# A change to a kernel

A Trainium2 kernel in Tile. Each change is traced through the code before it is run; then its result is given, and at the end why.

## The inputs

From the reference program:

~~~python
D_MODEL = 1024
BATCH = 1
SEQ = 1024
DEPTH = 1
CHUNK = 64
LEFT_CHUNKS = 8
BAND = (LEFT_CHUNKS + 1) * CHUNK
ATT_HEADS = 8
ATT_HEAD_DIM = 64
ATT_WIDTH = ATT_HEADS * ATT_HEAD_DIM
MAX_REL_DIST = 128
SGU_CHUNK = 128
SGU_GROUPS = 4
SGU_WIDTH = 512
SGU_GROUP_DIM = SGU_WIDTH // SGU_GROUPS
N_BRANCHES = 2
IN_WIDTH = 3 * ATT_WIDTH + 2 * SGU_WIDTH + N_BRANCHES * D_MODEL
D_FF = -(-(8 * D_MODEL) // (3 * 256)) * 256
EPS = 1e-6
kernel_name = "hybrid_chunk_attn_sgu_block"
_first_inputs = setup_inputs
_narrow_inputs = setup_inputs
~~~

The reference program's inputs, by name, type and shape:

~~~text
x: float32 [1, 1024, 1024]
norm_mix: float32 [1, 1024]
w_in: float32 [1, 1024, 4608]
att_rel_bias: float32 [1, 8, 257]
sgu_norm_gain: float32 [1, 512]
sgu_norm_bias: float32 [1, 512]
sgu_w: float32 [1, 4, 128, 128]
sgu_b: float32 [1, 4, 128]
w_br_att: float32 [1, 512, 1024]
w_br_sgu: float32 [1, 512, 1024]
b_gate: float32 [1, 2, 1024]
w_out: float32 [1, 1024, 1024]
norm_ffn: float32 [1, 1024]
w_ffn_in: float32 [1, 1024, 5632]
w_ffn_out: float32 [1, 2816, 1024]
norm_final: float32 [1024]
~~~

## The kernel

This version passes the check below.

~~~python
from contextlib import ExitStack
import numpy as np
import concourse.bass as bass
import concourse.tile as tile
from concourse import mybir
from concourse._compat import with_exitstack
from concourse.masks import make_identity
F32 = mybir.dt.float32
F32R = mybir.dt.float32r
AF = mybir.ActivationFunctionType
OP = mybir.AluOpType
P = 128
D = 1024
S = 1024
KB = D // P
HALF = 512
NT = S // P
HEADS = 8
DH = 64
PAIRS = HEADS // 2
BANDT = 5
GROUPS = 4
DFF = 2816
FB = DFF // P
CHUNKS = ((0, 8), (8, 16), (16, 22))
EPS = 1e-6
NEG = -1e30
GELU_A = 0.044715
GELU_C = 0.7978845608028654
@with_exitstack
def encoder_block(ctx: ExitStack, tc: tile.TileContext, xT, w_in, w_v, w_vs, w_att, w_sgu, w_out,
                  w_ffn_in, w_ffn_out, rel, sgu_wT, sgu_rows, sgu_b, vecs, out):
    nc = tc.nc
    PSUM = bass.MemoryType.PSUM
    const = ctx.enter_context(tc.tile_pool(name="const", bufs=1))
    slots = ctx.enter_context(tc.tile_pool(name="slots", bufs=43))
    wpool = ctx.enter_context(tc.tile_pool(name="wpool", bufs=3))
    tmps = ctx.enter_context(tc.tile_pool(name="tmps", bufs=7))
    small = ctx.enter_context(tc.tile_pool(name="small", bufs=4))
    ps_d = ctx.enter_context(tc.tile_pool(name="ps_d", bufs=3, space=PSUM))
    ps_w = ctx.enter_context(tc.tile_pool(name="ps_w", bufs=1, space=PSUM))
    ctx.enter_context(tc.manual_schedule())
    def slot(name, shape=(P, S), dt=F32):
        return slots.tile(list(shape), dt, name=name, tag="slot")
    def tmp(name, shape=(P, HALF), dt=F32):
        return tmps.tile(list(shape), dt, name=name, tag="tmp")
    def dense_ps(name):
        return ps_d.tile([P, HALF], F32, name=name, tag="dense")
    def wide_ps(name, tag, shape=(P, S)):
        return ps_w.tile(list(shape), F32, name=name, tag=tag)
    units = []
    def block(name, src, cols, keep=None):
        units.append(dict(name=name, src=src, cols=cols, keep=keep))
        return units[-1]
    state = {"dma": 0, "split": 0}
    def dma_to(n):
        while state["dma"] < min(n, len(units)):
            u = units[state["dma"]]
            u["raw"] = wpool.tile([P, u["cols"]], F32, name=u["name"] + "_raw", tag="raw", bufs=2)
            nc.sync.dma_start(u["raw"], u["src"])
            state["dma"] += 1
    def split_to(n):
        while state["split"] < min(n, len(units)):
            u = units[state["split"]]
            dma_to(state["split"] + 1)
            for part in ("hi", "lo"):
                if u["keep"]:
                    u[part] = slot(u["name"] + part, (P, u["cols"]), F32R)
                else:
                    u[part] = wpool.tile([P, u["cols"]], F32R, name=u["name"] + part, tag=part)
            nc.scalar.copy(u["hi"], u["raw"])
            nc.gpsimd.tensor_tensor(out=u["lo"], in0=u["raw"], in1=u["hi"].bitcast(F32), op=OP.subtract)
            state["split"] += 1
    def begin(u):
        n = units.index(u)
        split_to(n + 1)
        dma_to(n + 4)
        split_to(n + 3)
    def split(dst, src, lo_engine=None):
        hi, lo = dst
        nc.scalar.copy(hi, src)
        (lo_engine or nc.gpsimd).tensor_tensor(out=lo, in0=src, in1=hi.bitcast(F32), op=OP.subtract)
    def passes(u, k, rhs):
        hi, lo = rhs
        wh, wl = u["hi"][:, k * P:(k + 1) * P], u["lo"][:, k * P:(k + 1) * P]
        return ((wh, hi), (wh, lo), (wl, hi))
    def half_unit(u, rhs, half, ps):
        kc = len(rhs)
        s = slice(half * HALF, (half + 1) * HALF)
        for k in range(kc):
            for i, (w, x) in enumerate(passes(u, k, rhs[k])):
                nc.tensor.matmul(ps, w, x[:, s], start=k == 0 and i == 0, stop=k == kc - 1 and i == 2)
                yield
    def dense(u, rhs, evac):
        begin(u)
        for half in range(2):
            ps = dense_ps(f"{u['name']}_{half}")
            yield from half_unit(u, rhs, half, ps)
            evac(half, slice(half * HALF, (half + 1) * HALF), ps)
    def drain(*gens):
        for g in gens:
            for _ in g:
                pass
    qw, kw, uw = {}, {}, {}
    for j in range(PAIRS):
        qw[j] = block(f"wq{j}", w_in[j], D)
        kw[j] = block(f"wk{j}", w_in[4 + j], D)
        if j == 0:
            vw = [block(f"wv{i}", w_v[i], D, keep=True) for i in range(4)]
    vsw = [block(f"wvs{i}", w_vs[i], D, keep=True) for i in range(4)]
    for g in range(GROUPS):
        uw[g] = block(f"wu{g}", w_in[8 + g], D)
    gw = {}
    bw = {}
    for b, wb in enumerate((w_att, w_sgu)):
        for j in range(KB):
            gw[b, j] = block(f"wg{b}_{j}", w_in[12 + 8 * b + j], D)
            bw[b, j] = block(f"wb{b}_{j}", wb[j], HALF)
    ow = [block(f"wo{j}", w_out[j], D) for j in range(KB)]
    fg, fu, fo = {}, {}, {}
    for c, (c0, c1) in enumerate(CHUNKS):
        for f in range(c0, c1):
            fg[f] = block(f"fg{f}", w_ffn_in[f], D)
            fu[f] = block(f"fu{f}", w_ffn_in[FB + f], D)
        for j in range(KB):
            fo[c, j] = block(f"fo{c}_{j}", w_ffn_out[c][j], (c1 - c0) * P, keep=c == len(CHUNKS) - 1)
    vec = const.tile([P, 40], F32, name="vec")
    nc.sync.dma_start(vec, vecs)
    g_mix, g_ffn, g_fin, b_gate = vec[:, 0:8], vec[:, 8:16], vec[:, 16:24], vec[:, 24:40]
    ident = const.tile([P, P], F32, name="ident")
    make_identity(nc, ident)
    ones = const.tile([P, 1], F32, name="ones")
    nc.gpsimd.memset(ones, 1.0)
    minus_half = const.tile([P, NT], F32, name="minus_half")
    nc.gpsimd.memset(minus_half, -0.5)
    def inverse_rms(name, ss, n):
        a = small.tile([P, n], F32, name=name + "_a", tag="rms_a")
        y = small.tile([P, n], F32, name=name + "_y", tag="rms_y")
        t = small.tile([P, n], F32, name=name + "_t", tag="rms_t")
        nc.vector.tensor_scalar(a, ss, 1.0 / D, EPS, op0=OP.mult, op1=OP.add)
        return newton(y, a, t)
    def newton(y, a, t):
        nc.gpsimd.tensor_tensor(out=y, in0=a, in1=minus_half[:, :a.shape[1]], op=OP.pow)
        nc.vector.tensor_tensor(out=t, in0=y, in1=y, op=OP.mult)
        nc.vector.tensor_tensor(out=t, in0=t, in1=a, op=OP.mult)
        nc.vector.tensor_scalar(t, t, -0.5, 1.5, op0=OP.mult, op1=OP.add)
        nc.vector.tensor_tensor(out=y, in0=y, in1=t, op=OP.mult)
        return y
    def sum_features(name, acc, n, tag="v"):
        ps = wide_ps(name, tag, (P, HALF if tag == "v" else S))
        for i in range(n):
            nc.tensor.matmul(ps[:, i:i + 1], acc[:, i * P:(i + 1) * P], ones, start=True, stop=True)
        return ps[:, :n]
    def spread(name, cols, dst, n, tag="t"):
        ps = wide_ps(name, tag)
        for i in range(n):
            nc.tensor.transpose(ps[:, i * P:(i + 1) * P], cols[:, i:i + 1].to_broadcast([P, P]), ident)
        nc.scalar.copy(dst, ps[:, :n * P])
    dma_to(2)
    xg = []
    acc = slot("acc")
    for k in range(KB):
        xk = slot(f"x{k}")
        nc.sync.dma_start(xk, xT[k * P:(k + 1) * P, :])
        hi, lo = slot(f"xh{k}", dt=F32R), slot(f"xl{k}", dt=F32R)
        nc.scalar.activation(hi, xk, AF.Copy, scale=g_mix[:, k:k + 1])
        nc.vector.scalar_tensor_tensor(lo, xk, g_mix[:, k:k + 1], hi.bitcast(F32), op0=OP.mult, op1=OP.subtract)
        xg.append((hi, lo))
        if k == 0:
            split_to(2)
            nc.scalar.activation(acc, xk, AF.Square)
        else:
            nc.scalar.activation(xk, xk, AF.Square)
            nc.vector.tensor_tensor(out=acc, in0=acc, in1=xk, op=OP.add)
    first = [dense_ps("q0a"), dense_ps("q0b"), dense_ps("k0a"), wide_ps("k0b", "v", (P, HALF))]
    for k in range(KB):
        for i, u in enumerate((qw[0], kw[0])):
            for n, (w, x) in enumerate(passes(u, k, xg[k])):
                for half in range(2):
                    nc.tensor.matmul(first[2 * i + half], w, x[:, half * HALF:(half + 1) * HALF],
                                     start=k == 0 and n == 0, stop=k == KB - 1 and n == 2)
    begin(qw[0])
    begin(kw[0])
    def project(ps, pieces, t):
        for k in range(KB):
            u, i = pieces[k // 2], k % 2
            wh, wl = (u[part][:, i * HALF:(i + 1) * HALF] for part in ("hi", "lo"))
            hi, lo = (x[:, t * P:(t + 1) * P] for x in xg[k])
            for n, (a, b) in enumerate(((hi, wh), (hi, wl), (lo, wh))):
                nc.tensor.matmul(ps, a, b, start=k == 0 and n == 0, stop=k == KB - 1 and n == 2)
                yield
    dma_to(6)
    split_to(6)
    v = [slot(f"v{i}", (P, 2, HALF)) for i in range(NT // 2)]
    rstd = slot("rstd")
    rstd_tok = None
    def head_operands(j):
        return {n: (slot(f"{n}h{j}", dt=F32R), slot(f"{n}l{j}", dt=F32R)) for n in "qk"}
    def head_evac(n, dst, scale):
        def evac(half, s, ps):
            t = tmp(f"{n}t")
            nc.vector.scalar_tensor_tensor(t, ps, scale, rstd[:, s], op0=OP.mult, op1=OP.mult)
            split([d[:, s] for d in dst], t)
        return evac
    qk = {0: head_operands(0)}
    for i in range(NT // 2):
        ps = wide_ps(f"v{i}", "st"[i % 2], (P, 2, HALF))
        for n in range(2):
            drain(project(ps[:, n], vw, 2 * i + n))
            if i == 0 and n == 0:
                rstd_tok = inverse_rms("rms1", sum_features("ss1", acc, NT, "t"), NT)
                keep_tok = const.tile([P, NT], F32, name="rstd_tok")
                nc.vector.tensor_copy(keep_tok, rstd_tok)
                rstd_tok = keep_tok
        if i == 0:
            spread("bc1", rstd_tok, rstd, NT)
            for n, scale, tiles in (("q", DH ** -0.5, first[:2]), ("k", 1.0, first[2:])):
                for half in range(2):
                    head_evac(n, qk[0][n], scale)(half, slice(half * HALF, (half + 1) * HALF), tiles[half])
        for n in range(2):
            t = 2 * i + n
            nc.scalar.activation(v[i][:, n], ps[:, n], AF.Copy, scale=rstd_tok[:, t:t + 1])
    att = [slot(f"att{i}", (P, 2, HALF)) for i in range(NT // 2)]
    biases = {}
    def load_bias(h):
        b = slot(f"bias{h}", (P, BANDT * P))
        nc.sync.dma_start(b[:, 3 * P:], rel[h])
        nc.gpsimd.tensor_copy(b[:, :3 * P], b[:, 3 * P:3 * P + 1].to_broadcast([P, 3 * P]))
        nc.gpsimd.memset(b[DH:, :64], NEG)
        nc.gpsimd.memset(b[:DH, BANDT * P - 64:], NEG)
        biases[h] = b
    steps = [(h, t) for h in range(HEADS) for t in range(NT)]
    live = {}
    def scores(i):
        h, t = steps[i]
        nb = min(t + 1, BANDT)
        w = nb * P
        k0 = (t + 1) * P - w
        r = slice((h % 2) * DH, (h % 2) * DH + DH)
        ops = qk[h // 2]
        parts = 2 if nb == BANDT else 1
        c = w // parts
        ps = wide_ps(f"s{i}", "s", (P, 2, HALF))
        for a in range(parts):
            qs, ks = slice(t * P, (t + 1) * P), slice(k0 + a * c, k0 + (a + 1) * c)
            for n, (x, y) in enumerate(((0, 0), (0, 1), (1, 0))):
                nc.tensor.matmul(ps[:, a, :c], ops["q"][x][r, qs], ops["k"][y][r, ks], start=n == 0, stop=n == 2)
        p = slot(f"p{i}", (P, BANDT * P))
        low = small.tile([P, 1], F32, name=f"low{i}", tag="low")
        tot = small.tile([P, 1], F32, name=f"tot{i}", tag="tot")
        inv = small.tile([P, 1], F32, name=f"inv{i}", tag="inv")
        bias = biases[h][:, BANDT * P - w:]
        nc.vector.tensor_tensor_reduce(
            out=p[:, :w].rearrange("p (a c) -> p a c", a=parts), in0=ps[:, :parts, :c],
            in1=bias.rearrange("p (a c) -> p a c", a=parts), scale=-1.0, scalar=3e38,
            op0=OP.add, op1=OP.min, accum_out=low)
        live[i] = dict(p=p, low=low, tot=tot, inv=inv, nb=nb)
    def exponents(i):
        e = live[i]
        w = e["nb"] * P
        nc.scalar.activation(e["p"][:, :w], e["p"][:, :w], AF.Exp, bias=e["low"], scale=-1.0, accum_out=e["tot"])
        nc.vector.reciprocal(e["inv"], e["tot"])
    def turn(i):
        e = live[i]
        ps = wide_ps(f"t{i}", "t")
        for b in range(e["nb"]):
            nc.tensor.transpose(ps[:, b * P:(b + 1) * P], e["p"][:, b * P:(b + 1) * P], ident)
        e["pt"] = slot(f"pt{i}", (P, BANDT * P))
        nc.scalar.copy(e["pt"][:, :e["nb"] * P], ps[:, :e["nb"] * P])
    def values(i):
        h, t = steps[i]
        e = live.pop(i)
        ps = wide_ps(f"o{i}", "v", (P, HALF))[:, :DH]
        nb = e["nb"]
        for b in range(nb):
            kt = t - nb + 1 + b
            nc.tensor.matmul(ps, e["pt"][:, b * P:(b + 1) * P], v[kt // 2][:, kt % 2, h * DH:(h + 1) * DH],
                             start=b == 0, stop=b == nb - 1)
        nc.vector.tensor_scalar(att[t // 2][:, t % 2, h * DH:(h + 1) * DH], ps, e["inv"], None, op0=OP.mult)
    def project_pair(j):
        qk[j] = head_operands(j)
        yield from dense(qw[j], xg, head_evac("q", qk[j]["q"], DH ** -0.5))
        yield from dense(kw[j], xg, head_evac("k", qk[j]["k"], 1.0))
    def take(gen, n):
        for _ in range(n):
            if next(gen, 0) == 0:
                return
    load_bias(0)
    filler = iter(())
    for i in range(len(steps) + 2):
        if i < len(steps):
            h, t = steps[i]
            if t == 0 and h % 2 == 0:
                drain(filler)
                filler = project_pair(h // 2 + 1) if h // 2 + 1 < PAIRS else iter(())
            if t == 4 and h + 1 < HEADS:
                load_bias(h + 1)
            scores(i)
        take(filler, 3)
        if 1 <= i <= len(steps):
            turn(i - 1)
        if i < len(steps):
            exponents(i)
        take(filler, 3)
        if i >= 2:
            values(i - 2)
    split_to(units.index(vsw[-1]) + 1)
    rows = slot("rows", (P, 2, HALF))
    nc.sync.dma_start(rows, sgu_rows.partition_broadcast(P))
    mix = slot("mix", (P, 2, GROUPS, P))
    nc.sync.dma_start(mix[:, 0], sgu_wT)
    nc.sync.dma_start(mix[:, 1], sgu_b.partition_broadcast(P))
    for g in range(GROUPS):
        nc.gpsimd.affine_select(out=mix[:, 0, g], in_=mix[:, 0, g], pattern=[[1, P]], compare_op=OP.is_ge,
                                fill=0.0, base=0, channel_multiplier=-1)
    def twice_gelu(dst, x):
        a = tmp("gelu")
        nc.scalar.activation(a, x, AF.Square)
        nc.vector.tensor_scalar(a, a, GELU_A, 1.0, op0=OP.mult, op1=OP.add)
        nc.gpsimd.tensor_tensor(out=a, in0=a, in1=x, op=OP.mult)
        nc.scalar.activation(a, a, AF.Tanh, scale=GELU_C)
        nc.vector.scalar_tensor_tensor(dst, a, 1.0, x, op0=OP.add, op1=OP.mult)
    vh = [slot(f"vh{i}", (P, 2, HALF)) for i in range(NT // 2)]
    for t in range(NT):
        ps = dense_ps(f"vs{t}")
        drain(project(ps, vsw, t))
        x = tmp("vsx")
        nc.scalar.activation(x, ps, AF.Copy, scale=rstd_tok[:, t:t + 1])
        y = vh[t // 2][:, t % 2]
        twice_gelu(y, x)
        stats = small.tile([P, 6], F32, name=f"stats{t}", tag="stats")
        agg = small.tile([P, 2], F32, name=f"agg{t}", tag="agg")
        nc.vector.bn_stats(stats, y)
        nc.vector.bn_aggr(agg, stats)
        a, r, s = (small.tile([P, 1], F32, name=f"ln{n}{t}", tag=f"ln{n}") for n in "ars")
        nc.vector.tensor_scalar(a, agg[:, 1:2], 0.25, EPS, op0=OP.mult, op1=OP.add)
        newton(r, a, s)
        nc.vector.tensor_scalar(r, r, 0.5, None, op0=OP.mult)
        nc.vector.tensor_scalar(y, y, agg[:, 0:1], r, op0=OP.subtract, op1=OP.mult)
        nc.gpsimd.tensor_tensor(out=y, in0=y, in1=rows[:, 0], op=OP.mult)
        nc.gpsimd.tensor_tensor(out=y, in0=y, in1=rows[:, 1], op=OP.add)
    attT = []
    for j in range(PAIRS):
        pair = (slot(f"ah{j}", dt=F32R), slot(f"al{j}", dt=F32R))
        ps = wide_ps(f"at{j}", "st"[j % 2])
        for t in range(NT):
            nc.tensor.transpose(ps[:, t * P:(t + 1) * P], att[t // 2][:, t % 2, j * P:(j + 1) * P], ident)
        split(pair, ps, nc.vector)
        attT.append(pair)
    sgu = []
    def u_evac(g, pair):
        gu = {}
        def evac(half, s, ps):
            x = tmp("ux")
            nc.vector.tensor_tensor(out=x, in0=ps, in1=rstd[:, s], op=OP.mult)
            gu[half] = tmp("gu")
            twice_gelu(gu[half], x)
            if half == 0:
                return
            mp = wide_ps(f"mix{g}", "st"[g % 2], (P, NT, P))
            for t in range(NT):
                nc.tensor.matmul(mp[:, t], vh[t // 2][:, t % 2, g * P:(g + 1) * P], mix[:, 0, g], start=True, stop=True)
            for hf in range(2):
                m = tmp("mixed")
                nc.vector.tensor_tensor(out=m.rearrange("p (n t) -> p n t", n=4), in0=mp[:, 4 * hf:4 * hf + 4],
                                        in1=mix[:, 1, g][:, None, :].to_broadcast([P, 4, P]), op=OP.add)
                nc.vector.scalar_tensor_tensor(m, m, 0.5, gu[hf], op0=OP.mult, op1=OP.mult)
                split([d[:, hf * HALF:(hf + 1) * HALF] for d in pair], m)
        return evac
    for g in range(GROUPS):
        pair = (slot(f"sh{g}", dt=F32R), slot(f"sl{g}", dt=F32R))
        drain(dense(uw[g], xg, u_evac(g, pair)))
        sgu.append(pair)
    m0, merged = [], []
    def gate_evac(b, j, gate):
        def evac(half, s, ps):
            gate[half] = tmp("gate")
            nc.vector.tensor_tensor(out=gate[half], in0=ps, in1=rstd[:, s], op=OP.mult)
            nc.scalar.activation(gate[half], gate[half], AF.Sigmoid, bias=b_gate[:, 8 * b + j:8 * b + j + 1])
        return evac
    def branch_evac(b, j, gate):
        def evac(half, s, ps):
            if b == 0:
                nc.vector.tensor_tensor(out=m0[j][:, s], in0=ps, in1=gate[half], op=OP.mult)
                return
            m = tmp("merged")
            nc.vector.tensor_tensor(out=m, in0=ps, in1=gate[half], op=OP.mult)
            nc.gpsimd.tensor_tensor(out=m, in0=m, in1=m0[j][:, s], op=OP.add)
            split([d[:, s] for d in merged[j]], m, nc.vector)
        return evac
    for b, rhs in enumerate((attT, sgu)):
        for j in range(KB):
            if b == 0:
                m0.append(slot(f"m0_{j}"))
            else:
                merged.append((slot(f"mh{j}", dt=F32R), slot(f"ml{j}", dt=F32R)))
            gate = {}
            drain(dense(gw[b, j], xg, gate_evac(b, j, gate)),
                  dense(bw[b, j], rhs, branch_evac(b, j, gate)))
    acc = slot("acc2")
    h, hg = [], []
    def add_squares(j, s):
        if j == 0:
            nc.scalar.activation(acc[:, s], h[j][:, s], AF.Square)
            return
        q = tmp("sq")
        nc.scalar.activation(q, h[j][:, s], AF.Square)
        nc.gpsimd.tensor_tensor(out=acc[:, s], in0=acc[:, s], in1=q, op=OP.add)
    def out_evac(j):
        def evac(half, s, ps):
            x = h[j][:, s]
            nc.vector.tensor_tensor(out=x, in0=x, in1=ps, op=OP.add)
            hi, lo = (d[:, s] for d in hg[j])
            nc.scalar.activation(hi, x, AF.Copy, scale=g_ffn[:, j:j + 1])
            nc.vector.scalar_tensor_tensor(lo, x, g_ffn[:, j:j + 1], hi.bitcast(F32), op0=OP.mult, op1=OP.subtract)
            add_squares(j, s)
        return evac
    def residual(j):
        if j < KB:
            h.append(slot(f"h{j}"))
            nc.sync.dma_start(h[j], xT[j * P:(j + 1) * P, :])
    residual(0)
    for j in range(KB):
        residual(j + 1)
        hg.append((slot(f"hh{j}", dt=F32R), slot(f"hl{j}", dt=F32R)))
        drain(dense(ow[j], merged, out_evac(j)))
    rstd = slot("rstd2")
    first_ffn = dense(fg[0], hg, None)
    def silu_evac(keep):
        def evac(half, s, ps):
            t = tmp("g")
            nc.vector.tensor_tensor(out=t, in0=ps, in1=rstd[:, s], op=OP.mult)
            nc.scalar.activation(t, t, AF.Silu)
            nc.gpsimd.tensor_tensor(out=t, in0=t, in1=rstd[:, s], op=OP.mult)
            keep[half] = t
        return evac
    def act_evac(keep, pair):
        def evac(half, s, ps):
            t = keep[half]
            nc.vector.tensor_tensor(out=t, in0=ps, in1=t, op=OP.mult)
            split([d[:, s] for d in pair], t, nc.vector)
        return evac
    def ffn_in(f, act, evac=None):
        keep = {}
        pair = (slot(f"fh{f}", dt=F32R), slot(f"fl{f}", dt=F32R))
        act.append(pair)
        yield from dense(fg[f], hg, silu_evac(keep) if evac is None else evac(silu_evac(keep)))
        yield from dense(fu[f], hg, act_evac(keep, pair))
    def with_norm(inner):
        held = []
        def evac(half, s, ps):
            held.append((half, s, ps))
            if half == 1:
                cols = inverse_rms("rms2", sum_features("ss2", acc, NT), NT)
                spread("bc2", cols, rstd, NT)
                for a in held:
                    inner(*a)
        return evac
    def fo_evac(j):
        def evac(half, s, ps):
            nc.vector.tensor_tensor(out=h[j][:, s], in0=h[j][:, s], in1=ps, op=OP.add)
        return evac
    for c, (c0, c1) in enumerate(CHUNKS):
        act = []
        for f in range(c0, c1):
            drain(ffn_in(f, act, with_norm if f == 0 else None))
        if c + 1 < len(CHUNKS):
            for j in range(KB):
                drain(dense(fo[c, j], act, fo_evac(j)))
    c = len(CHUNKS) - 1
    acc = slot("acc3")
    rstd = slot("rstd3")
    for half in range(2):
        s = slice(half * HALF, (half + 1) * HALF)
        for j in range(KB):
            if half == 0:
                begin(fo[c, j])
            ps = dense_ps(f"last{half}_{j}")
            drain(half_unit(fo[c, j], act, half, ps))
            fo_evac(j)(half, s, ps)
            add_squares(j, s)
            nc.gpsimd.tensor_scalar(h[j][:, s], h[j][:, s], g_fin[:, j:j + 1], None, op0=OP.mult)
        n = HALF // P
        cols = inverse_rms(f"rms3_{half}", sum_features(f"ss3_{half}", acc[:, s], n), n)
        spread(f"bc3_{half}", cols, rstd[:, s], n)
        for j in range(KB):
            nc.vector.tensor_tensor(out=h[j][:, s], in0=h[j][:, s], in1=rstd[:, s], op=OP.mult)
            nc.sync.dma_start(out[j * P:(j + 1) * P, s], h[j][:, s])
def _blocks(w):
    k, n = w.shape[0] // P, w.shape[1] // P
    return np.ascontiguousarray(w.reshape(k, P, n, P).transpose(2, 1, 0, 3).reshape(n, P, k * P))
def _pieces(w):
    return np.ascontiguousarray(w.reshape(4, 2, P, HALF).transpose(0, 2, 1, 3).reshape(4, P, 2 * HALF))
def kernel(**inputs):
    import concourse.bacc as _bacc
    from concourse.bass_utils import run_bass_kernel_spmd as _run
    a = {n: np.asarray(v) for n, v in inputs.items()}
    w_in = a["w_in"][0]
    far = np.clip(P + np.arange(P)[:, None] - np.arange(2 * P)[None, :], -P, P) + P
    w2 = a["w_ffn_out"][0]
    arrays = {
        "xT": a["x"][0].T,
        "w_in": _blocks(np.concatenate([w_in[:, :1024], w_in[:, 1536:2048], w_in[:, 2560:]], axis=1)),
        "w_v": _pieces(w_in[:, 1024:1536]),
        "w_vs": _pieces(w_in[:, 2048:2560]),
        "w_att": _blocks(a["w_br_att"][0]),
        "w_sgu": _blocks(a["w_br_sgu"][0]),
        "w_out": _blocks(a["w_out"][0]),
        "w_ffn_in": _blocks(a["w_ffn_in"][0]),
        "w_ffn_out0": _blocks(w2[CHUNKS[0][0] * P:CHUNKS[0][1] * P]),
        "w_ffn_out1": _blocks(w2[CHUNKS[1][0] * P:CHUNKS[1][1] * P]),
        "w_ffn_out2": _blocks(w2[CHUNKS[2][0] * P:CHUNKS[2][1] * P]),
        "rel": a["att_rel_bias"][0][:, far],
        "sgu_wT": a["sgu_w"][0].transpose(2, 0, 1),
        "sgu_rows": np.concatenate([a["sgu_norm_gain"], a["sgu_norm_bias"]], axis=0),
        "sgu_b": a["sgu_b"][0],
        "vecs": np.concatenate([a["norm_mix"][0].reshape(KB, P).T, a["norm_ffn"][0].reshape(KB, P).T,
                                a["norm_final"].reshape(KB, P).T, a["b_gate"][0].reshape(2 * KB, P).T], axis=1),
    }
    arrays = {f"in_{n}": np.ascontiguousarray(v) for n, v in arrays.items()}
    nc = _bacc.Bacc("TRN2", target_bir_lowering=False, num_devices=1, dynamic_dma_scratch_size=1024)
    aps = {n[3:]: nc.dram_tensor(n, v.shape, mybir.dt.from_np(v.dtype), kind="ExternalInput").ap()
           for n, v in arrays.items()}
    aps["w_ffn_out"] = [aps.pop(f"w_ffn_out{i}") for i in range(len(CHUNKS))]
    out = nc.dram_tensor("out", (D, S), F32, kind="ExternalOutput").ap()
    with tile.TileContext(nc) as tc:
        encoder_block(tc, out=out, **aps)
    r = _run(nc, [arrays], core_ids=[0])
    return np.ascontiguousarray(np.asarray(r.results[0]["out"]).T)[None]
~~~

## The check

Each version is built for the chip and then run in the instruction-level simulator with its race detector on. The run must end, and the outputs must be finite and agree with the reference within bounds. A version can fail by a data race, a semaphore race, a deadlock, NaN or inf, wrong values, a read of memory that it has not written, or a refusal by the build. The simulator fills memory that was never written with NaN and refuses most reads of bytes that still belong to an earlier tile. Tile gives a tile its slot at its first write; tiles of one tag take their slots in the order in which the code first writes them, while other ready work may be reordered; a deadlock over slots is found when the kernel is built.

## Change 1, to the kernel above

~~~diff
--- before.py
+++ after.py
@@ -33,15 +33,15 @@
     nc = tc.nc
     PSUM = bass.MemoryType.PSUM
     const = ctx.enter_context(tc.tile_pool(name="const", bufs=1))
-    slots = ctx.enter_context(tc.tile_pool(name="slots", bufs=43))
-    wpool = ctx.enter_context(tc.tile_pool(name="wpool", bufs=3))
+    slots = ctx.enter_context(tc.tile_pool(name="slots", bufs=39))
+    wpool = ctx.enter_context(tc.tile_pool(name="wpool", bufs=2))
     tmps = ctx.enter_context(tc.tile_pool(name="tmps", bufs=7))
     small = ctx.enter_context(tc.tile_pool(name="small", bufs=4))
     ps_d = ctx.enter_context(tc.tile_pool(name="ps_d", bufs=3, space=PSUM))
     ps_w = ctx.enter_context(tc.tile_pool(name="ps_w", bufs=1, space=PSUM))
     ctx.enter_context(tc.manual_schedule())
-    def slot(name, shape=(P, S), dt=F32):
-        return slots.tile(list(shape), dt, name=name, tag="slot")
+    def slot(name, shape=(P, S), dt=F32, pool=slots):
+        return pool.tile(list(shape), dt, name=name, tag="slot")
     def tmp(name, shape=(P, HALF), dt=F32):
         return tmps.tile(list(shape), dt, name=name, tag="tmp")
     def dense_ps(name):
@@ -56,7 +56,7 @@
     def dma_to(n):
         while state["dma"] < min(n, len(units)):
             u = units[state["dma"]]
-            u["raw"] = wpool.tile([P, u["cols"]], F32, name=u["name"] + "_raw", tag="raw", bufs=2)
+            u["raw"] = wpool.tile([P, u["cols"]], F32, name=u["name"] + "_raw", tag="raw")
             nc.sync.dma_start(u["raw"], u["src"])
             state["dma"] += 1
     def split_to(n):
@@ -74,8 +74,8 @@
     def begin(u):
         n = units.index(u)
         split_to(n + 1)
-        dma_to(n + 4)
-        split_to(n + 3)
+        dma_to(n + 3)
+        split_to(n + 2)
     def split(dst, src, lo_engine=None):
         hi, lo = dst
         nc.scalar.copy(hi, src)
@@ -107,9 +107,9 @@
         kw[j] = block(f"wk{j}", w_in[4 + j], D)
         if j == 0:
             vw = [block(f"wv{i}", w_v[i], D, keep=True) for i in range(4)]
-    vsw = [block(f"wvs{i}", w_vs[i], D, keep=True) for i in range(4)]
     for g in range(GROUPS):
         uw[g] = block(f"wu{g}", w_in[8 + g], D)
+    vsw = [block(f"wvs{i}", w_vs[i], D, keep=True) for i in range(4)]
     gw = {}
     bw = {}
     for b, wb in enumerate((w_att, w_sgu)):
@@ -191,16 +191,30 @@
                 yield
     dma_to(6)
     split_to(6)
-    v = [slot(f"v{i}", (P, 2, HALF)) for i in range(NT // 2)]
+    v = [(slot(f"vh{i}", (P, 2, HALF), F32R), slot(f"vl{i}", (P, 2, HALF), F32R)) for i in range(NT // 2)]
     rstd = slot("rstd")
-    rstd_tok = None
+    rstd_tok = const.tile([P, NT], F32, name="rstd_tok")
     def head_operands(j):
-        return {n: (slot(f"{n}h{j}", dt=F32R), slot(f"{n}l{j}", dt=F32R)) for n in "qk"}
-    def head_evac(n, dst, scale):
-        def evac(half, s, ps):
-            t = tmp(f"{n}t")
-            nc.vector.scalar_tensor_tensor(t, ps, scale, rstd[:, s], op0=OP.mult, op1=OP.mult)
-            split([d[:, s] for d in dst], t)
+        return {n: slot(f"{n}{j}", dt=F32R) for n in ("qa", "qb", "ka", "kb", "kl")}
+    def q_evac(o):
+        def evac(half, s, ps):
+            t = tmp("qt")
+            nc.vector.scalar_tensor_tensor(t, ps, DH ** -0.5, rstd[:, s], op0=OP.mult, op1=OP.mult)
+            nc.scalar.copy(o["qa"][:DH, s], t[:DH])
+            nc.scalar.copy(o["qb"][DH:, s], t[DH:])
+            nc.vector.tensor_tensor(out=o["qa"][DH:, s], in0=t[:DH], in1=o["qa"][:DH, s].bitcast(F32), op=OP.subtract)
+            nc.vector.tensor_tensor(out=o["qb"][:DH, s], in0=t[DH:], in1=o["qb"][DH:, s].bitcast(F32), op=OP.subtract)
+        return evac
+    def k_evac(o):
+        def evac(half, s, ps):
+            t = tmp("kt")
+            nc.vector.tensor_tensor(out=t, in0=ps, in1=rstd[:, s], op=OP.mult)
+            nc.scalar.copy(o["ka"][:DH, s], t[:DH])
+            nc.scalar.copy(o["kb"][DH:, s], t[DH:])
+            nc.vector.tensor_copy(o["ka"][DH:, s], o["ka"][:DH, s].bitcast(F32))
+            nc.vector.tensor_copy(o["kb"][:DH, s], o["kb"][DH:, s].bitcast(F32))
+            for n, r in (("ka", slice(0, DH)), ("kb", slice(DH, P))):
+                nc.gpsimd.tensor_tensor(out=o["kl"][r, s], in0=t[r], in1=o[n][r, s].bitcast(F32), op=OP.subtract)
         return evac
     qk = {0: head_operands(0)}
     for i in range(NT // 2):
@@ -208,26 +222,27 @@
         for n in range(2):
             drain(project(ps[:, n], vw, 2 * i + n))
             if i == 0 and n == 0:
-                rstd_tok = inverse_rms("rms1", sum_features("ss1", acc, NT, "t"), NT)
-                keep_tok = const.tile([P, NT], F32, name="rstd_tok")
-                nc.vector.tensor_copy(keep_tok, rstd_tok)
-                rstd_tok = keep_tok
+                nc.vector.tensor_copy(rstd_tok, inverse_rms("rms1", sum_features("ss1", acc, NT, "t"), NT))
         if i == 0:
             spread("bc1", rstd_tok, rstd, NT)
-            for n, scale, tiles in (("q", DH ** -0.5, first[:2]), ("k", 1.0, first[2:])):
+            for evac, tiles in ((q_evac(qk[0]), first[:2]), (k_evac(qk[0]), first[2:])):
                 for half in range(2):
-                    head_evac(n, qk[0][n], scale)(half, slice(half * HALF, (half + 1) * HALF), tiles[half])
+                    evac(half, slice(half * HALF, (half + 1) * HALF), tiles[half])
         for n in range(2):
             t = 2 * i + n
-            nc.scalar.activation(v[i][:, n], ps[:, n], AF.Copy, scale=rstd_tok[:, t:t + 1])
-    att = [slot(f"att{i}", (P, 2, HALF)) for i in range(NT // 2)]
+            hi, lo = (x[:, n] for x in v[i])
+            nc.scalar.activation(hi, ps[:, n], AF.Copy, scale=rstd_tok[:, t:t + 1])
+            nc.vector.scalar_tensor_tensor(lo, ps[:, n], rstd_tok[:, t:t + 1], hi.bitcast(F32),
+                                           op0=OP.mult, op1=OP.subtract)
+    att = [slot(f"att{j}") for j in range(PAIRS)]
     biases = {}
+    band = BANDT * P
     def load_bias(h):
-        b = slot(f"bias{h}", (P, BANDT * P))
+        b = apool.tile([P, band], F32, name=f"bias{h}", tag="bias")
         nc.sync.dma_start(b[:, 3 * P:], rel[h])
         nc.gpsimd.tensor_copy(b[:, :3 * P], b[:, 3 * P:3 * P + 1].to_broadcast([P, 3 * P]))
         nc.gpsimd.memset(b[DH:, :64], NEG)
-        nc.gpsimd.memset(b[:DH, BANDT * P - 64:], NEG)
+        nc.gpsimd.memset(b[:DH, band - 64:], NEG)
         biases[h] = b
     steps = [(h, t) for h in range(HEADS) for t in range(NT)]
     live = {}
@@ -236,83 +251,57 @@
         nb = min(t + 1, BANDT)
         w = nb * P
         k0 = (t + 1) * P - w
-        r = slice((h % 2) * DH, (h % 2) * DH + DH)
-        ops = qk[h // 2]
+        o = qk[h // 2]
+        q, k, r = ((o["qa"], o["ka"], slice(0, DH)), (o["qb"], o["kb"], slice(DH, P)))[h % 2]
         parts = 2 if nb == BANDT else 1
         c = w // parts
         ps = wide_ps(f"s{i}", "s", (P, 2, HALF))
+        qs = slice(t * P, (t + 1) * P)
         for a in range(parts):
-            qs, ks = slice(t * P, (t + 1) * P), slice(k0 + a * c, k0 + (a + 1) * c)
-            for n, (x, y) in enumerate(((0, 0), (0, 1), (1, 0))):
-                nc.tensor.matmul(ps[:, a, :c], ops["q"][x][r, qs], ops["k"][y][r, ks], start=n == 0, stop=n == 2)
-        p = slot(f"p{i}", (P, BANDT * P))
-        low = small.tile([P, 1], F32, name=f"low{i}", tag="low")
-        tot = small.tile([P, 1], F32, name=f"tot{i}", tag="tot")
-        inv = small.tile([P, 1], F32, name=f"inv{i}", tag="inv")
-        bias = biases[h][:, BANDT * P - w:]
+            ks = slice(k0 + a * c, k0 + (a + 1) * c)
+            nc.tensor.matmul(ps[:, a, :c], q[:, qs], k[:, ks], start=True, stop=False)
+            nc.tensor.matmul(ps[:, a, :c], q[r, qs], o["kl"][r, ks], start=False, stop=True)
+        p = apool.tile([P, band], F32, name=f"p{i}", tag="p")
+        low, tot, inv = (small.tile([P, 1], F32, name=f"{n}{i}", tag=n) for n in ("low", "tot", "inv"))
+        bias = biases[h][:, band - w:]
         nc.vector.tensor_tensor_reduce(
             out=p[:, :w].rearrange("p (a c) -> p a c", a=parts), in0=ps[:, :parts, :c],
             in1=bias.rearrange("p (a c) -> p a c", a=parts), scale=-1.0, scalar=3e38,
             op0=OP.add, op1=OP.min, accum_out=low)
-        live[i] = dict(p=p, low=low, tot=tot, inv=inv, nb=nb)
+        live[i] = dict(p=p[:, :w], low=low, tot=tot, inv=inv, nb=nb)
     def exponents(i):
         e = live[i]
-        w = e["nb"] * P
-        nc.scalar.activation(e["p"][:, :w], e["p"][:, :w], AF.Exp, bias=e["low"], scale=-1.0, accum_out=e["tot"])
+        nc.scalar.activation(e["p"], e["p"], AF.Exp, bias=e["low"], scale=-1.0, accum_out=e["tot"])
         nc.vector.reciprocal(e["inv"], e["tot"])
+        nc.vector.tensor_scalar(e["p"], e["p"], e["inv"], None, op0=OP.mult)
     def turn(i):
         e = live[i]
         ps = wide_ps(f"t{i}", "t")
         for b in range(e["nb"]):
             nc.tensor.transpose(ps[:, b * P:(b + 1) * P], e["p"][:, b * P:(b + 1) * P], ident)
-        e["pt"] = slot(f"pt{i}", (P, BANDT * P))
-        nc.scalar.copy(e["pt"][:, :e["nb"] * P], ps[:, :e["nb"] * P])
+        w = e["nb"] * P
+        hi, lo = (apool.tile([P, band], F32R, name=f"pt{n}{i}", tag=f"pt{n}") for n in "hl")
+        nc.scalar.copy(hi[:, :w], ps[:, :w])
+        nc.vector.tensor_tensor(out=lo[:, :w], in0=ps[:, :w], in1=hi[:, :w].bitcast(F32), op=OP.subtract)
+        e["pt"] = (hi, lo)
     def values(i):
         h, t = steps[i]
         e = live.pop(i)
-        ps = wide_ps(f"o{i}", "v", (P, HALF))[:, :DH]
+        hi, lo = e["pt"]
+        ps = wide_ps(f"o{i}", "v", (P, HALF))[:DH, :P]
         nb = e["nb"]
         for b in range(nb):
             kt = t - nb + 1 + b
-            nc.tensor.matmul(ps, e["pt"][:, b * P:(b + 1) * P], v[kt // 2][:, kt % 2, h * DH:(h + 1) * DH],
-                             start=b == 0, stop=b == nb - 1)
-        nc.vector.tensor_scalar(att[t // 2][:, t % 2, h * DH:(h + 1) * DH], ps, e["inv"], None, op0=OP.mult)
+            vh, vl = (x[:, kt % 2, h * DH:(h + 1) * DH] for x in v[kt // 2])
+            bs = slice(b * P, (b + 1) * P)
+            for n, (x, y) in enumerate(((vh, hi), (vh, lo), (vl, hi))):
+                nc.tensor.matmul(ps, x, y[:, bs], start=b == 0 and n == 0, stop=b == nb - 1 and n == 2)
+        r = slice((h % 2) * DH, (h % 2) * DH + DH)
+        nc.vector.tensor_copy(att[h // 2][r, t * P:(t + 1) * P], ps)
     def project_pair(j):
         qk[j] = head_operands(j)
-        yield from dense(qw[j], xg, head_evac("q", qk[j]["q"], DH ** -0.5))
-        yield from dense(kw[j], xg, head_evac("k", qk[j]["k"], 1.0))
-    def take(gen, n):
-        for _ in range(n):
-            if next(gen, 0) == 0:
-                return
-    load_bias(0)
-    filler = iter(())
-    for i in range(len(steps) + 2):
-        if i < len(steps):
-            h, t = steps[i]
-            if t == 0 and h % 2 == 0:
-                drain(filler)
-                filler = project_pair(h // 2 + 1) if h // 2 + 1 < PAIRS else iter(())
-            if t == 4 and h + 1 < HEADS:
-                load_bias(h + 1)
-            scores(i)
-        take(filler, 3)
-        if 1 <= i <= len(steps):
-            turn(i - 1)
-        if i < len(steps):
-            exponents(i)
-        take(filler, 3)
-        if i >= 2:
-            values(i - 2)
-    split_to(units.index(vsw[-1]) + 1)
-    rows = slot("rows", (P, 2, HALF))
-    nc.sync.dma_start(rows, sgu_rows.partition_broadcast(P))
-    mix = slot("mix", (P, 2, GROUPS, P))
-    nc.sync.dma_start(mix[:, 0], sgu_wT)
-    nc.sync.dma_start(mix[:, 1], sgu_b.partition_broadcast(P))
-    for g in range(GROUPS):
-        nc.gpsimd.affine_select(out=mix[:, 0, g], in_=mix[:, 0, g], pattern=[[1, P]], compare_op=OP.is_ge,
-                                fill=0.0, base=0, channel_multiplier=-1)
+        yield from dense(qw[j], xg, q_evac(qk[j]))
+        yield from dense(kw[j], xg, k_evac(qk[j]))
     def twice_gelu(dst, x):
         a = tmp("gelu")
         nc.scalar.activation(a, x, AF.Square)
@@ -320,7 +309,56 @@
         nc.gpsimd.tensor_tensor(out=a, in0=a, in1=x, op=OP.mult)
         nc.scalar.activation(a, a, AF.Tanh, scale=GELU_C)
         nc.vector.scalar_tensor_tensor(dst, a, 1.0, x, op0=OP.add, op1=OP.mult)
-    vh = [slot(f"vh{i}", (P, 2, HALF)) for i in range(NT // 2)]
+    gu = []
+    def project_u(g):
+        gu.append(slot(f"gu{g}"))
+        def evac(half, s, ps):
+            x = tmp("ux")
+            nc.vector.tensor_tensor(out=x, in0=ps, in1=rstd[:, s], op=OP.mult)
+            twice_gelu(gu[g][:, s], x)
+        yield from dense(uw[g], xg, evac)
+    def take(gen, n):
+        for _ in range(n):
+            if next(gen, 0) == 0:
+                return
+    with tc.tile_pool(name="apool", bufs=2) as apool:
+        load_bias(0)
+        filler = iter(())
+        for i in range(len(steps) + 2):
+            if i < len(steps):
+                h, t = steps[i]
+                if t == 0 and h % 2 == 0:
+                    drain(filler)
+                    j = h // 2 + 1
+                    filler = project_pair(j) if j < PAIRS else (x for g in range(GROUPS - 1) for x in project_u(g))
+                    share = 3 if j < PAIRS else 5
+                if t == 4 and h + 1 < HEADS:
+                    load_bias(h + 1)
+                scores(i)
+            take(filler, share)
+            if 1 <= i <= len(steps):
+                turn(i - 1)
+            if i < len(steps):
+                exponents(i)
+            take(filler, share)
+            if i >= 2:
+                values(i - 2)
+        drain(filler)
+    late = ctx.enter_context(tc.tile_pool(name="late", bufs=6))
+    drain(project_u(GROUPS - 1))
+    split_to(units.index(vsw[-1]) + 1)
+    rows = slot("rows", (P, 2, HALF), pool=late)
+    nc.sync.dma_start(rows, sgu_rows.partition_broadcast(P))
+    mix = slot("mix", (P, 2, GROUPS, P), pool=late)
+    nc.sync.dma_start(mix[:, 0], sgu_wT)
+    nc.sync.dma_start(mix[:, 1], sgu_b.partition_broadcast(P))
+    for g in range(GROUPS):
+        nc.gpsimd.affine_select(out=mix[:, 0, g], in_=mix[:, 0, g], pattern=[[1, P]], compare_op=OP.is_ge,
+                                fill=0.0, base=0, channel_multiplier=-1)
+    attT = []
+    for j in range(PAIRS):
+        attT.append((slot(f"ah{j}", dt=F32R, pool=late), slot(f"al{j}", dt=F32R)))
+    vh = [slot(f"vs{i}", (P, 2, HALF)) for i in range(NT // 2)]
     for t in range(NT):
         ps = dense_ps(f"vs{t}")
         drain(project(ps, vsw, t))
@@ -339,38 +377,22 @@
         nc.vector.tensor_scalar(y, y, agg[:, 0:1], r, op0=OP.subtract, op1=OP.mult)
         nc.gpsimd.tensor_tensor(out=y, in0=y, in1=rows[:, 0], op=OP.mult)
         nc.gpsimd.tensor_tensor(out=y, in0=y, in1=rows[:, 1], op=OP.add)
-    attT = []
-    for j in range(PAIRS):
-        pair = (slot(f"ah{j}", dt=F32R), slot(f"al{j}", dt=F32R))
-        ps = wide_ps(f"at{j}", "st"[j % 2])
+        if t % 2:
+            split(attT[t // 2], att[t // 2], nc.vector)
+    sgu = []
+    def mix_positions(g):
+        pair = (slot(f"sh{g}", dt=F32R), slot(f"sl{g}", dt=F32R))
+        sgu.append(pair)
+        mp = wide_ps(f"mix{g}", "st"[g % 2], (P, NT, P))
         for t in range(NT):
-            nc.tensor.transpose(ps[:, t * P:(t + 1) * P], att[t // 2][:, t % 2, j * P:(j + 1) * P], ident)
-        split(pair, ps, nc.vector)
-        attT.append(pair)
-    sgu = []
-    def u_evac(g, pair):
-        gu = {}
-        def evac(half, s, ps):
-            x = tmp("ux")
-            nc.vector.tensor_tensor(out=x, in0=ps, in1=rstd[:, s], op=OP.mult)
-            gu[half] = tmp("gu")
-            twice_gelu(gu[half], x)
-            if half == 0:
-                return
-            mp = wide_ps(f"mix{g}", "st"[g % 2], (P, NT, P))
-            for t in range(NT):
-                nc.tensor.matmul(mp[:, t], vh[t // 2][:, t % 2, g * P:(g + 1) * P], mix[:, 0, g], start=True, stop=True)
-            for hf in range(2):
-                m = tmp("mixed")
-                nc.vector.tensor_tensor(out=m.rearrange("p (n t) -> p n t", n=4), in0=mp[:, 4 * hf:4 * hf + 4],
-                                        in1=mix[:, 1, g][:, None, :].to_broadcast([P, 4, P]), op=OP.add)
-                nc.vector.scalar_tensor_tensor(m, m, 0.5, gu[hf], op0=OP.mult, op1=OP.mult)
-                split([d[:, hf * HALF:(hf + 1) * HALF] for d in pair], m)
-        return evac
-    for g in range(GROUPS):
-        pair = (slot(f"sh{g}", dt=F32R), slot(f"sl{g}", dt=F32R))
-        drain(dense(uw[g], xg, u_evac(g, pair)))
-        sgu.append(pair)
+            nc.tensor.matmul(mp[:, t], vh[t // 2][:, t % 2, g * P:(g + 1) * P], mix[:, 0, g], start=True, stop=True)
+        for half in range(2):
+            s = slice(half * HALF, (half + 1) * HALF)
+            m = tmp("mixed")
+            nc.vector.tensor_tensor(out=m.rearrange("p (n t) -> p n t", n=4), in0=mp[:, 4 * half:4 * half + 4],
+                                    in1=mix[:, 1, g][:, None, :].to_broadcast([P, 4, P]), op=OP.add)
+            nc.vector.scalar_tensor_tensor(m, m, 0.5, gu[g][:, s], op0=OP.mult, op1=OP.mult)
+            split([d[:, s] for d in pair], m)
     m0, merged = [], []
     def gate_evac(b, j, gate):
         def evac(half, s, ps):
@@ -391,13 +413,15 @@
     for b, rhs in enumerate((attT, sgu)):
         for j in range(KB):
             if b == 0:
-                m0.append(slot(f"m0_{j}"))
+                m0.append(slot(f"m0_{j}", pool=late if j >= 6 else slots))
             else:
-                merged.append((slot(f"mh{j}", dt=F32R), slot(f"ml{j}", dt=F32R)))
+                merged.append([slot(f"m{n}{j}", dt=F32R, pool=late if j < 2 else slots) for n in "hl"])
             gate = {}
             drain(dense(gw[b, j], xg, gate_evac(b, j, gate)),
                   dense(bw[b, j], rhs, branch_evac(b, j, gate)))
-    acc = slot("acc2")
+            if b == 0 and j < GROUPS:
+                mix_positions(j)
+    acc = slot("acc2", pool=late)
     h, hg = [], []
     def add_squares(j, s):
         if j == 0:
@@ -424,7 +448,7 @@
         residual(j + 1)
         hg.append((slot(f"hh{j}", dt=F32R), slot(f"hl{j}", dt=F32R)))
         drain(dense(ow[j], merged, out_evac(j)))
-    rstd = slot("rstd2")
+    rstd = slot("rstd2", pool=late)
     first_ffn = dense(fg[0], hg, None)
     def silu_evac(keep):
         def evac(half, s, ps):
@@ -440,9 +464,9 @@
             nc.vector.tensor_tensor(out=t, in0=ps, in1=t, op=OP.mult)
             split([d[:, s] for d in pair], t, nc.vector)
         return evac
-    def ffn_in(f, act, evac=None):
+    def ffn_in(f, c0, act, evac=None):
         keep = {}
-        pair = (slot(f"fh{f}", dt=F32R), slot(f"fl{f}", dt=F32R))
+        pair = [slot(f"f{n}{f}", dt=F32R, pool=late if f - c0 < 2 else slots) for n in "hl"]
         act.append(pair)
         yield from dense(fg[f], hg, silu_evac(keep) if evac is None else evac(silu_evac(keep)))
         yield from dense(fu[f], hg, act_evac(keep, pair))
@@ -463,13 +487,13 @@
     for c, (c0, c1) in enumerate(CHUNKS):
         act = []
         for f in range(c0, c1):
-            drain(ffn_in(f, act, with_norm if f == 0 else None))
+            drain(ffn_in(f, c0, act, with_norm if f == 0 else None))
         if c + 1 < len(CHUNKS):
             for j in range(KB):
                 drain(dense(fo[c, j], act, fo_evac(j)))
     c = len(CHUNKS) - 1
-    acc = slot("acc3")
-    rstd = slot("rstd3")
+    acc = slot("acc3", pool=late)
+    rstd = slot("rstd3", pool=late)
     for half in range(2):
         s = slice(half * HALF, (half + 1) * HALF)
         for j in range(KB):
~~~

### Trace

1. Hunks in order.
- Pools: `slots` 43 to 39, `wpool` 3 to 2, and `raw` takes the pool's 2. `slot()` gains `pool`.
- `begin`: DMA goes to n+3 and split to n+2.
- Unit order: `wu` now precedes `wvs`.
- `v` becomes F32R pairs. q/k become five tiles `qa, qb, ka, kb, kl`. `rstd_tok` is a direct const tile.
- `att` is feature-major. `bias`, `p`, `pth`, `ptl` move to `apool` (2 each).
- `scores` uses one K=128 and one K=64 matmul. `p` is normalised before `turn`. `values` gives [64,128] in tag `v`.
- `project_u` joins the filler. `late` (6 slots) opens after `apool` closes.
- The attention transposes go; `split(attT, att)` enters the SGU loop. `mix_positions` runs inside the b=0 loop.
- `m0_6/7`, merged 0 and 1, `acc2`, `rstd2`, two FFN pairs per chunk, `acc3` and `rstd3` go to `late`.

2. Space in bytes. Old: 43·4096 = 176128, wpool (2+3+3)·4096 = 32768, tmps 14336; sum 223232. New base: 39·4096 = 159744, wpool 6·4096 = 24576, tmps 14336; sum 198656. `apool` is 4 tags·2·2560 = 20480, giving 219136. `late` is 24576, giving 223232, equal to the old sum. `const` and `small` keep their tags and sizes. `late` opens after the `with` ends, so the two do not stack. It fits.

3. Weight ring, steady state. At `begin(n)` with dma = n+2 and split = n+1, `dma_to(n+3)` loads unit n+2 into unit n's raw slot, already split. `split_to(n+2)` writes unit n+1's hi/lo into unit n-1's slots, whose matmuls came earlier. For `wq1` (n=6, dma=split=6): `split_to(7)`, `dma_to(9)` where unit 8 takes unit 6's raw, then `split_to(8)`. The `first` block needs wq0 and wk0 together: exactly two hi and two lo slots. Closed.

4. Weight ring at the start. `begin(qw[0])`: dma 3, split 2. `begin(kw[0])`: dma 4, split 3. Then `dma_to(6)` precedes `split_to(6)`. Unit 4 reuses unit 2's raw (split). Unit 5 reuses unit 3's raw, whose readers are traced only in the following `split_to(6)`. In the old code split had reached 4 here, so this inversion is new. Is it a cycle? The waiting instruction is a sync DMA. Unit 3's split is a scalar copy and a gpsimd subtract, which need raw 3 (loaded) and two `slot` slots (free, step 5). Neither needs unit 5. The stated rule orders only first writes of one tag, and `manual_schedule()` orders each engine's own instructions; the DMA is on the sync queue and the split on scalar and gpsimd, so the split can go ahead and free the slot. No cycle under these rules, though a scheduler held to one strict trace order across all engines would stop here. It remains the main risk.

5. `slot` count up to attention, limit 39. x 8 + xg 16 + acc 1 = 25, plus wv 8 = 33 even if no x is freed. After `ss1` acc and the x tiles are free: xg 16 + wv 8 + rstd 1 + qk0 5 + v 8 = 38. Then wv goes: 30. Fits by one.

6. Attention. Fixed: xg 16, rstd 1, v 8 = 25. Pair 0: qk0 5, qk1 5, att 1 = 36. Pair 1: 37. Pair 2: 38. Pair 3: 25 + qk3 5 + att 4 + gu 3 = 37. `qk[j+2]` is created after `drain(filler)` at pair j+1's first step, by which time the last `scores` of pair j has been issued. Closed.

7. `apool` rings. `scores(i)` writes p_i while p_{i-1} lives; p_{i-2} was read by `turn(i-2)` in trip i-1. `turn(i-1)` writes pt_{i-1} while pt_{i-2} awaits `values(i-2)`; pt_{i-3} was read in trip i-1. Bias h+1 arrives at t=4, when bias h-1 is finished. Last trips i=64, 65 only turn and consume. Two buffers suffice.

8. SGU norm phase. xg 16, rstd 1, att 4, gu 4 = 25, wvs 8 = 33. Then vs0 34; al0 35, freeing att0: 34; vs1 35, al1 36 to 35; vs2 36, al2 37 to 36; vs3 37, al3 38 to 37. Peak 38. `late`: rows, mix, ah0..3 = 6.

9. Gate loop b=0. Start: 16+1+gu 4+al 4+vs 4 = 29. j=0: m0 30, sh/sl 32, gu freed 31. j=1: 34 to 33. j=2: 36 to 35. j=3: 36, at most 38, then gu3 and vs freed: 33. m0_4, m0_5: 35. `late`: ah 4 + m0_6 + m0_7 = 6, since mix's last read is in `mix_positions(3)`. b=1: al is free, 31; merged 0 and 1 bring late to 6. m0_0 and m0_1 free: 29. Each j=2..5 peaks at 31, 32, 33, 34; j=6: 35; j=7: 37. `sgu` is filled before b=1 reads it. Closed.

10. Output and FFN. merged 12 + h 8 + hg 16 = 36; late: merged 4 + acc2 = 5. FFN chunk 0: 24 + 12 = 36; late: acc2, rstd2, 4 = 6. Last chunk: h 8, hg 16, act 8, plus one prefetched `fo` pair = 34; later 8+8+16 = 32. late: f 4 + acc3 + rstd3 = 6, with rstd2's last reader in the last `silu_evac`. Closed.

11. Score algebra. Even head: qa = [hi; lo], ka = [hi; hi], so K=128 gives qhi·khi + qlo·khi; then `q[r]` hi with `kl[r]`. Odd: qb = [lo; hi], kb = [hi; hi], r = 64:128, hi with kl. These are the three old products. All partitions of qa, qb, ka, kb, kl are written for both halves before the reads.

12. Operand legality. In `q_evac` the DVE inputs start together at 0 (or both at 64); only the output moves, so the two-input quadrant hazard in the Trainium skill's VectorE page does not arise. `kl` on gpsimd keeps input and output partitions equal and is SBUF only. `lo` from `ps` and `hi` has one PSUM input, within the Trainium skill's PSUM page limit. Writers of F32R matmul operands write them as F32R. The K=128 and K=64 matmuls share a bank; they are not separate row tiles of one mode, since the first covers all rows, and matmuls complete in order.

13. `values`: lhsT v [keys,64], rhs pt [keys,128], out [64 features,128 queries]. The copy goes to `att[h//2][r, t*P:...]`, so att[j] holds features 128j.., as `w_att` block k expects. `inv` varies per query, which is p's partition, and is applied before transposing. Start only at b=0, n=0. PSUM stays 3+2+2+1 = 8 banks.

14. Generators. The filler expression yields None, and `take` compares with 0, so it continues. `share` is set at i=0. Pairs give 96 yields against 96 takes; three `wu` units give 144 against at most 180, and `drain(filler)` ends the rest. `project_u(3)` prefetches only wvs0.

15. Weighing. Space, slot counts (peak 38 of 39), algebra and operands close. The riskiest access is unit 5's raw load before unit 3's split; it closes because `split_to(6)` needs nothing behind that DMA. The forecast is a pass, with a build-time slot deadlock as the alternative.

Verdict before the run: it passes the check (chance of passing: 80 in 100).

### Result

The version passed the check.

## Why change 1 passed

A near version deadlocked:

~~~text
DeadlockException: Deadlock detected!
Tile ml5_5379 (needed by I-5465, InstTensorTensor from kernel.py::82) is waiting for a slot of tag 'slot' of pool 'slots' (bufs=39); all of that tag's slots are held by m0_5_4557, m0_6_4654, m0_7_4751, mh0_4848, mh1_4954, mh2_5060, mh3_5166, mh4_5272, mh5_5378, ml0_4849, ml1_4955, ml2_5061, ml3_5167, ml4_5273, rstd_297, sh0_4085, sh1_4203, sh2_4321, sh3_4439, sl0_4086, sl1_4204, sl2_4322, sl3_4440, xh0_96, xh1_111, xh2_119, xh3_127, xh4_135, xh5_143, xh6_151, xh7_159, xl0_97, xl1_112, xl2_120, xl3_128, xl4_136, xl5_144, xl6_152, xl7_160.
[cut]
~~~

From that version to this one:

~~~diff
--- before.py
+++ after.py
@@ -414,7 +414,7 @@
         for j in range(KB):
             if b == 0:
-                m0.append(slot(f"m0_{j}"))
+                m0.append(slot(f"m0_{j}", pool=late if j >= 6 else slots))
             else:
-                merged.append((slot(f"mh{j}", dt=F32R), slot(f"ml{j}", dt=F32R)))
+                merged.append([slot(f"m{n}{j}", dt=F32R, pool=late if j < 2 else slots) for n in "hl"])
             gate = {}
             drain(dense(gw[b, j], xg, gate_evac(b, j, gate)),
@@ -442,5 +442,5 @@
     def residual(j):
         if j < KB:
-            h.append(slot(f"h{j}", pool=late if j < 4 else slots))
+            h.append(slot(f"h{j}"))
             nc.sync.dma_start(h[j], xT[j * P:(j + 1) * P, :])
     residual(0)
@@ -465,7 +465,7 @@
             split([d[:, s] for d in pair], t, nc.vector)
         return evac
-    def ffn_in(f, act, evac=None):
+    def ffn_in(f, c0, act, evac=None):
         keep = {}
-        pair = (slot(f"fh{f}", dt=F32R), slot(f"fl{f}", dt=F32R))
+        pair = [slot(f"f{n}{f}", dt=F32R, pool=late if f - c0 < 2 else slots) for n in "hl"]
         act.append(pair)
         yield from dense(fg[f], hg, silu_evac(keep) if evac is None else evac(silu_evac(keep)))
@@ -488,11 +488,11 @@
         act = []
         for f in range(c0, c1):
-            drain(ffn_in(f, act, with_norm if f == 0 else None))
+            drain(ffn_in(f, c0, act, with_norm if f == 0 else None))
         if c + 1 < len(CHUNKS):
             for j in range(KB):
                 drain(dense(fo[c, j], act, fo_evac(j)))
     c = len(CHUNKS) - 1
-    acc = slot("acc3")
-    rstd = slot("rstd3")
+    acc = slot("acc3", pool=late)
+    rstd = slot("rstd3", pool=late)
     for half in range(2):
         s = slice(half * HALF, (half + 1) * HALF)
~~~

The tightest rule here is slot supply. The message shows that a tile of tag `slot` waits until one of the pool's 39 slots is released.

In the near version every `m0` and `merged` tile came from `slots`. When `ml5` was needed, the holders were m0_5 to m0_7 (3), mh0 to mh5 (6), ml0 to ml4 (5), rstd (1), sh/sl (8) and xh/xl (16), which is 39. `ml5` would be the fortieth. `m0_5` is still read by this trip's `branch_evac`, `m0_6` and `m0_7` by later trips, and xh/xl by later gates, so none can be released first.

The passing lines are `pool=late if j >= 6 else slots` for m0 and `pool=late if j < 2 else slots` for merged. At j=5 `slots` then holds 16+1+8 fixed, m0_5, and merged 2 to 5 (8), which is 34. The b=1 peak is 37 at j=7. `late` holds m0_6, m0_7 and the four tiles of merged 0 and 1, exactly its 6, after the ah tiles have had their last read in b=0.

The highest counts elsewhere are 38 of 39: the `v` tiles, the third head pair, `al3` in the SGU loop, and `sh3`/`sl3` at j=3 of b=0. All but the third head pair are upper bounds, since they still count tiles (wv, wvs, `vs`) whose last read is traced before that first write. The deadlock is found at build, so nothing of the near version reaches a chip.

The trace in hindsight. The forecast was right. Step 9 decided it: its b=1 peaks of 31 to 37 and `late` at 6 recount correctly, and it covers the place where the near version stopped. Step 15 instead named unit 5's raw load as riskiest. That doubt, opened in step 4 on how the scheduler reorders, is settled for this build by the pass.

Step 14 is false in "prefetches only wvs0": `dma_to(n + 3)` also loads wvs1 into a raw buffer, and only the split stops at wvs0. The slot counts do not change. Step 12's view of the K=128 and K=64 matmuls in one bank is not run on a chip.

To carry over. When a change cuts a pool and moves some tiles to a second pool, count the live tiles of both pools trip by trip through each loop that fills a new list while still reading an old one, including the tiles that later trips read.
